# A change to a kernel

A Trainium2 kernel in Tile for eight cores. Each change is traced through the code before it is run; then its result is given, and at the end why.

## The inputs

From the reference program:

~~~python
D_MODEL = 1024
BATCH = 1
SEQ = 1024
DEPTH = 1
N_HEADS_ATTN = 8
HEAD_DIM = 64
D_ATTN = N_HEADS_ATTN * HEAD_DIM
Q_BLOCK = 128
D_SSM = D_MODEL // 2
SSM_GROUP = 16
N_SSM_GROUPS = D_SSM // SSM_GROUP
SSM_STATE = 64
DT_MIN = 1e-3
DT_MAX = 1e-1
N_EXPERT_GROUPS = 4
EXPERTS_PER_GROUP = 8
N_EXPERTS = N_EXPERT_GROUPS * EXPERTS_PER_GROUP
TOP_K = 2
D_EXPERT = D_MODEL // 4
D_IN_PROJ = 3 * D_ATTN + N_HEADS_ATTN + D_SSM + 2 * D_MODEL
EPS = 1e-6
NEG_INF = -1e30
kernel_name = "hybrid_fox_s5_hier_moe_block"
~~~

## The kernel

This version passes the check below. Parts that the changes do not touch are left out, as marked.

~~~python
import concourse.bass as bass
import concourse.tile as tile
from concourse import mybir
BF = mybir.dt.bfloat16
F16 = mybir.dt.float16
F32 = mybir.dt.float32
I32 = mybir.dt.int32
OP = mybir.AluOpType
AF = mybir.ActivationFunctionType
AX = mybir.AxisListType
CORES = ("core_a", "core_b", "hbm")
GROUPS = [list(range(8))]
EPS = 1e-6
CAP = 24
HC = CAP // 2
NS = 4 * CAP
NSL = 8 * NS
MAGIC = 12582912.0
TWO_PI = 6.283185307179586
def input_shard_spec():
    return {
        "ssm_A_re": (None, CORES, None),
        "ssm_A_im": (None, CORES, None),
        "ssm_log_dt": (None, CORES),
        "ssm_B_re": (None, CORES, None, None),
        "ssm_B_im": (None, CORES, None, None),
        "ssm_C_re": (None, CORES, None, None),
        "ssm_C_im": (None, CORES, None, None),
        "ssm_D": (None, CORES),
        "b_forget": (None, CORES),
    }
def bc(ap, axis, n):
    u = ap.unsqueeze(axis)
    shape = list(u.shape)
    shape[axis] = n
    return u.to_broadcast(shape)
def kernel(tc, ins, outs):
    nc = tc.nc
    V, A, G, PE, SY = nc.vector, nc.scalar, nc.gpsimd, nc.tensor, nc.sync
# ... lines 40 to 43 left out
    with es:
        ET = mybir.EngineType
        es.enter_context(tc.manual_schedule(engines={ET.PE, ET.Activation, ET.DVE, ET.SP, ET.Pool}))
        P = es.enter_context(tc.tile_pool(name="persist", bufs=1))
        DR = es.enter_context(tc.tile_pool(name="dram", bufs=1, space=bass.MemoryType.DRAM))
        ps_t = es.enter_context(tc.tile_pool(name="ps_t", bufs=2, space=bass.MemoryType.PSUM))
        ps_m = es.enter_context(tc.tile_pool(name="ps_m", bufs=2, space=bass.MemoryType.PSUM))
        ps_a = es.enter_context(tc.tile_pool(name="ps_a", bufs=2, space=bass.MemoryType.PSUM))
        def sb(pool, shape, dt, name, tag=None):
            return pool.tile(shape, dt, name=name, tag=tag) if tag else pool.tile(shape, dt, name=name)
        def pt(shape, dt=F32, name="pt"):
            return ps_t.tile(shape, dt, tag="t", name=name)
        def pm(shape=(128, 512), name="pm"):
            return ps_m.tile(list(shape), F32, tag="m", name=name)
        def pa(shape=(128, 2, 512), name="pa"):
            return ps_a.tile(list(shape), F32, tag="a", name=name)
        def rsq_ops(o, x, shape, name):
            t = sb(pA, shape, F32, name + "t")
            y = sb(pA, shape, F32, name + "y")
            ops = [
                lambda: V.tensor_scalar(out=t[:].bitcast(I32), in0=x.bitcast(I32), scalar1=1, scalar2=None, op0=OP.logical_shift_right),
                lambda: V.tensor_scalar(out=y[:].bitcast(I32), in0=t[:].bitcast(I32), scalar1=-1.0, scalar2=float(0x5F3759DF), op0=OP.mult, op1=OP.add),
            ]
            for it in range(2):
                ops += [
                    lambda: V.tensor_tensor(out=t[:], in0=y[:], in1=y[:], op=OP.mult),
                    lambda: V.scalar_tensor_tensor(out=t[:], in0=t[:], scalar=0.5, in1=x, op0=OP.mult, op1=OP.mult),
                    lambda it=it: V.scalar_tensor_tensor(out=o if it else y[:], in0=t[:], scalar=1.5, in1=y[:], op0=OP.subtract, op1=OP.mult),
                ]
            return ops
        def weave(*chains):
            chains = [list(c) for c in chains]
            while any(chains):
                for c in chains:
                    if c:
                        c.pop(0)()
        def rsq(o, x, shape, name):
            weave(rsq_ops(o, x, shape, name))
        w_in = ins["w_in"].rearrange("o (k p) n -> p (o k) n", p=128)
        pA_cm = tc.tile_pool(name="phA", bufs=1)
        pA = pA_cm.__enter__()
# ... lines 85 to 89 left out
            def __init__(self, dsts):
                self.cm = tc.collective(replica_groups=GROUPS, shared_outs=[d[:] for d in dsts], sems=len(dsts))
                self.c = self.cm.__enter__()
                self.n = 0
            def send(self, dst, src, **kw):
                sem = self.c.sems[self.n]
                self.n += 1
                inc = self.c.remote_dma_broadcast_einops(dst[:], src[:], remote_sem=sem, **kw)
                self.c.wait_inc(sem, inc, acquire=[dst[:]])
            def close(self):
                self.cm.__exit__(None, None, None)
# ... lines 101 to 110 left out
        are = sb(pA, [128, 4], BF, "are")
# ... lines 112 to 121 left out
        A.dma_start(out=gm[:], in_=ins["norm_mix_g"].rearrange("o (k p) -> p (o k)", p=128))
        A.dma_start(out=ldt[:], in_=ins["ssm_log_dt"][0].partition_broadcast(128))
# ... lines 124 to 171 left out
        G.affine_select(out=idf[:], in_=idf[:], compare_op=OP.not_equal, fill=1.0, base=0, pattern=[[-1, 128]], channel_multiplier=1)
        idb = sb(P, [128, 128], BF, "idb")
        idh = sb(P, [128, 128], F16, "idh")
        G.tensor_copy(out=idb[:], in_=idf[:])
# ... lines 176 to 180 left out
        G.dma_start(out=Cs[:, 0:64], in_=ins["ssm_C_re"].rearrange("o g c n -> (o g c) n"))
        G.dma_start(out=Cs[:, 64:128], in_=ins["ssm_C_im"].rearrange("o g c n -> (o g c) n"))
# ... lines 183 to 185 left out
        G.dma_start(out=dbc[:].rearrange("p g c -> p (g c)"), in_=ins["ssm_D"][0].partition_broadcast(128))
        qA = sb(pA, [67, 1024], F16, "qA")
        kA = sb(pA, [67, 1024], F16, "kA")
        qB = sb(pA, [128, 1024], F16, "qB")
        kB = sb(pA, [128, 1024], F16, "kB")
        Tq = sb(pA, [128, 8, 128], F16, "Tq")
        Tk = sb(pA, [128, 8, 128], F16, "Tk")
        Tc = sb(pA, [128, 8, 67], F16, "Tc")
        one8 = sb(pA, [128, 8], F32, "one8")
        Vt = sb(pA, [128, 8, 64], F16, "Vt")
# ... lines 196 to 200 left out
        A.copy(out=gmf[:], in_=gm[:])
        A.activation(out=dt_[:], in_=ldt[:], func=AF.Exp)
# ... lines 203 to 211 left out
        fl = sb(pA, [128, 8], F32, "fl")
        zph = {}
        def xtile(j, eng):
            tp = pt([128, 8, 128], BF, "tp")
            for k in range(8):
                PE.transpose(tp[:, k, :], xs[j // 2][:, j % 2, k * 128:(k + 1) * 128], idb[:])
            if eng is V:
                V.tensor_copy(out=xTs[:, :, :, j], in_=tp[:])
            else:
                A.copy(out=xTs[:, :, :, j], in_=tp[:])
        def zslot(j):
            if j < 4:
                return 0, j
            return j // 2 - 1, j % 2
        def zhi(j):
            g, m = zslot(j)
            if m == 0:
                zph[g] = pa((128, 4, 256), "zp") if g < 2 else pm((128, 2, 256), "zp2")
            for k in range(8):
                PE.matmul(zph[g][:, m, 0:193], xTs[:, k, :, j], whi[:, k, :], start=(k == 0), stop=False)
        def zlo(j):
            g, m = zslot(j)
            for k in range(8):
                PE.matmul(zph[g][:, m, 0:129], xTs[:, k, :, j], wlo[:, k, :], start=False, stop=(k == 7))
        def zmm(j):
            zhi(j)
            zlo(j)
        GR = ((0, 4), (4, 6), (6, 8))
        def zsq(g):
            a, b = GR[g]
            A.activation(out=sq[:, a:b, :], in_=zph[g][:, 0:b - a, 0:128], func=AF.Square)
        def zuc(g):
            a, b = GR[g]
            A.copy(out=zu[:, a:b, :], in_=zph[g][:, 0:b - a, 129:193])
        def zred(g):
            a, b = GR[g]
            V.tensor_reduce(out=ssqk[:, a:b, :], in_=sq[:, a:b, :].rearrange("p j (a d) -> p j a d", a=2), axis=AX.X, op=OP.add)
# ... lines 249 to 253 left out
        G.tensor_tensor(out=whi[:, :, 129:193], in0=wur[:], in1=bc(gm[:], 2, 64), op=OP.mult)
        V.tensor_tensor(out=wfs[:], in0=wf[:, :, 0], in1=gmf[:], op=OP.mult)
        V.tensor_copy(out=whi[:, :, 128], in_=wfs[:])
# ... lines 257 to 264 left out
        A.activation(out=junk[:], in_=xown[:], func=AF.Square, accum_out=ssn[:])
        link.send(ssa, ssn, repeat="R p f -> S p R f")
        ard = sb(pA, [128, 4], F32, "ard")
        V.tensor_tensor(out=ard[:], in0=are[:], in1=dt_[:], op=OP.mult)
        trn = sb(pA, [128, 4], F32, "trn")
        V.scalar_tensor_tensor(out=trn[:], in0=aim[:], scalar=1.0 / TWO_PI, in1=dt_[:], op0=OP.mult, op1=OP.mult)
        pw = sb(pA, [128, 4, 17], F32, "pw")
        V.tensor_tensor(out=pw[:], in0=bc(ard[:], 2, 17), in1=bc(io17[:], 1, 4), op=OP.mult)
        ph = sb(pA, [128, 4, 17], F32, "ph")
        V.tensor_tensor(out=ph[:], in0=bc(trn[:], 2, 17), in1=bc(io17[:], 1, 4), op=OP.mult)
        f8 = sb(pA, [128, 4], F32, "f8")
        f8r = sb(pA, [128, 4], F32, "f8r")
        V.tensor_scalar(out=f8[:], in0=trn[:], scalar1=8.0, scalar2=None, op0=OP.mult)
        mag = sb(pA, [128, 4, 17], F32, "mag")
        A.activation(out=mag[:], in_=pw[:], func=AF.Exp)
        def trig_args(src, n, name):
            r = sb(pA, [128, 4, n], F32, name + "r", name + "rs")
            q = sb(pA, [128, 4, n], F32, name + "q")
            a = sb(pA, [128, 4, n], F32, name + "a")
            return (r, q, a), [
                lambda: V.tensor_scalar(out=q[:], in0=src, scalar1=MAGIC, scalar2=-MAGIC, op0=OP.add, op1=OP.add),
                lambda: V.tensor_tensor(out=r[:], in0=src, in1=q[:], op=OP.subtract),
                lambda: V.scalar_tensor_tensor(out=a[:], in0=r[:], scalar=-1.0, in1=r[:], op0=OP.mult, op1=OP.min),
            ]
        def trig_act(r, q, a):
            A.activation(out=q[:], in_=r[:], func=AF.Sin, scale=TWO_PI * 0.9999999)
            A.activation(out=a[:], in_=a[:], func=AF.Sin, scale=TWO_PI, bias=hpi[:])
            return q, a
# ... lines 293 to 299 left out
        ph2 = sb(pA, [128, 4, 128], F32, "ph2", "ph2")
        G.tensor_tensor(out=ph2[:], in0=bc(f8[:], 2, 128), in1=bc(io128[:], 1, 4), op=OP.mult)
        sn, cs = trig_act(*tg)
        zlo(0)
        xtile(2, V)
        tw, tw_ops = trig_args(ph2[:], 128, "tw")
        zmm(1)
        xtile(3, A)
        den = sb(pA, [128, 4], F32, "den")
        t4 = sb(pA, [128, 4], F32, "t4")
        weave(tw_ops, [
            lambda: V.tensor_tensor(out=den[:], in0=are[:], in1=are[:], op=OP.mult),
            lambda: V.tensor_tensor(out=t4[:], in0=aim[:], in1=aim[:], op=OP.mult),
# ... lines 313 to 315 left out
        SIN, COS = trig_act(*tw)
        A.preload_act_table_set("natural_log_exp_and_others")
        A.mul(B2[0:64], B2[0:64], -1.0)
        Pr = sb(pA, [128, 4, 17], F32, "Pr")
        Pi = sb(pA, [128, 4, 17], F32, "Pi")
        G.tensor_tensor(out=Pr[:], in0=mag[:], in1=cs[:], op=OP.mult)
        G.tensor_tensor(out=Pi[:], in0=mag[:], in1=sn[:], op=OP.mult)
# ... lines 323 to 327 left out
        wim = sb(pA, [128, 4], F32, "wim")
        G.tensor_scalar(out=a1[:], in0=Pr[:, :, 1], scalar1=-1.0, scalar2=None, op0=OP.add)
        G.tensor_tensor(out=t5[:], in0=Pi[:, :, 1], in1=aim[:], op=OP.mult)
        G.tensor_tensor(out=t6[:], in0=Pi[:, :, 1], in1=are[:], op=OP.mult)
        G.tensor_tensor(out=t4[:], in0=a1[:], in1=are[:], op=OP.mult)
        G.tensor_tensor(out=t7[:], in0=a1[:], in1=aim[:], op=OP.mult)
        G.tensor_tensor(out=t4[:], in0=t4[:], in1=t5[:], op=OP.add)
        G.tensor_tensor(out=t6[:], in0=t6[:], in1=t7[:], op=OP.subtract)
        G.tensor_tensor(out=wre[:], in0=t4[:], in1=den[:], op=OP.mult)
        G.tensor_tensor(out=wim[:], in0=t6[:], in1=den[:], op=OP.mult)
# ... lines 338 to 342 left out
        G.tensor_tensor(out=Er[:], in0=Pr[:, :, 9:17], in1=wreb, op=OP.mult)
        G.tensor_tensor(out=e1[:], in0=Pi[:, :, 9:17], in1=wimb, op=OP.mult)
        G.tensor_tensor(out=Ei[:], in0=Pr[:, :, 9:17], in1=wimb, op=OP.mult)
        G.tensor_tensor(out=e2_[:], in0=Pi[:, :, 9:17], in1=wreb, op=OP.mult)
        G.tensor_tensor(out=Er[:], in0=Er[:], in1=e1[:], op=OP.subtract)
        G.tensor_tensor(out=Ei[:], in0=Ei[:], in1=e2_[:], op=OP.add)
        def cplx(o, r, i, x1, x2, op, n, name):
            ta = sb(pA, [128, 4, n, 16], F32, name, "cxa")
            tb = sb(pA, [128, 4, n, 16], F32, name + "b", "cxb")
            G.tensor_tensor(out=ta[:], in0=bc(r, 3, 16), in1=bc(x1, 2, n), op=OP.mult)
            G.tensor_tensor(out=tb[:], in0=bc(i, 3, 16), in1=bc(x2, 2, n), op=OP.mult)
            G.tensor_tensor(
                out=o.rearrange("p g n c -> p g (n c)"),
                in0=ta[:].rearrange("p g n c -> p g (n c)"),
                in1=tb[:].rearrange("p g n c -> p g (n c)"), op=op)
        tri = sb(P, [128, 128], F32, "tri")
        G.memset(tri[:], 1.0)
        G.affine_select(out=tri[:], in_=tri[:], compare_op=OP.is_gt, fill=0.0, base=0, pattern=[[1, 128]], channel_multiplier=-1)
        G.tensor_copy(out=idh[:], in_=idf[:])
        Bpow = sb(pA, [128, 4, 8, 16], F16, "Bpow")
        cplx(Bpow[:], Er[:], Ei[:], B1[:], B2[:], OP.add, 8, "bt")
        Bsh = sb(pA, [128, 4, 240], F16, "Bsh")
        G.memset(Bsh[:], 0.0)
        G.tensor_copy(out=Bsh[:, :, 112:128], in_=Bpow[:, :, 7, :])
        zmm(2)
        xtile(4, V)
# ... lines 369 to 372 left out
        Cn = sb(pA, [64, 2, 128], BF, "Cn")
        A.copy(out=Cn[:, 0, 0:64], in_=Cs[:, 0:64])
        A.mul(Cn[:, 0, 64:128], Cs[:, 64:128], -1.0)
        A.mul(Cn[:, 1, 0:64], Cs[:, 64:128], -1.0)
        A.mul(Cn[:, 1, 64:128], Cs[:, 0:64], -1.0)
        sel = sb(pA, [128, 8], F32, "sel")
        sel16 = sb(pA, [128, 16], F32, "sel16")
        V.tensor_reduce(out=sel[:], in_=idf[:].rearrange("p (b a) -> p b a", a=16), axis=AX.X, op=OP.add)
        V.tensor_reduce(out=sel16[:], in_=idf[:].rearrange("p (b a) -> p a b", a=16), axis=AX.X, op=OP.add)
        bff = sb(pA, [128, 1], F32, "bff")
        V.tensor_copy(out=bff[:], in_=bf_[:])
        gqk = sb(pA, [128, 64], F32, "gqk")
        V.scalar_tensor_tensor(out=gqk[:], in0=gq[:], scalar=0.125, in1=gk[:], op0=OP.mult, op1=OP.mult)
        msx = sb(pA, [128, 8], F32, "msx")
        emsx = sb(pA, [128, 8], F32, "emsx")
        rstd = sb(pA, [128, 8], F32, "rstd")
        qk = sb(pA, [128, 8, 2, 64], F32, "qk")
        rqk = sb(pA, [128, 8, 2], F32, "rqk")
        def nat(ap):
            return ap.rearrange("p (c j) -> p j c", j=8)
        def qk_stat(a, b):
            hs = slice(a, b)
            return [lambda: V.scalar_tensor_tensor(out=ssqk[:, hs], in0=ssqk[:, hs], scalar=1.0 / 64, in1=bc(emsx[:, hs], 2, 2), op0=OP.mult, op1=OP.add)] + rsq_ops(rqk[:, hs, :], ssqk[:, hs, :], [128, b - a, 2], "rq%d" % a)
        def qk_apply(a, b, gs):
            hs = slice(a, b)
            def kpart(g):
                c, d = GR[g]
                V.tensor_tensor(out=qk[:, c:d, 1], in0=zph[g][:, 0:d - c, 64:128], in1=bc(rqk[:, c:d, 1], 2, 64), op=OP.mult)
                if d == b:
                    A.copy(out=Tk[:, hs, 64:128], in_=qk[:, hs, 1])
            def qpart(g, j):
                V.scalar_tensor_tensor(out=qk[:, j, 0], in0=zph[g][:, j - GR[g][0], 0:64], scalar=rqk[:, j, 0:1], in1=gqk[:], op0=OP.mult, op1=OP.mult)
                if j == b - 1:
                    A.copy(out=Tq[:, hs, 0:64], in_=qk[:, hs, 0])
            return [lambda g=g: kpart(g) for g in gs] + [lambda g=g, j=j: qpart(g, j) for g in gs for j in range(*GR[g])] + [
                lambda: V.tensor_tensor(out=Tk[:, hs, 0:64], in0=qk[:, hs, 1], in1=Tk[:, hs, 64:128], op=OP.subtract),
                lambda: V.tensor_tensor(out=Tq[:, hs, 64:128], in0=qk[:, hs, 0], in1=Tq[:, hs, 0:64], op=OP.subtract),
            ]
        def qk_ka(h, name):
            ka = pt([64, 4, 128], F16, name)
            for j in range(4):
                PE.transpose(ka[:, j, :], Tk[:, 4 * h + j, 64:128], idh[:])
            return ka
        def qk_tqk(h, name):
            t = pm((128, 512), name)[:].bitcast(F16).rearrange("p (a j n) -> p a j n", a=2, j=4)
            for a, src in ((0, Tq), (1, Tk)):
                for j in range(4):
                    PE.transpose(t[:, a, j, :], src[:, 4 * h + j, :], idh[:])
            return t[:, 0], t[:, 1]
        V.tensor_scalar(out=msx[:], in0=ssa[:, :, 0], scalar1=1.0 / 1024, scalar2=EPS, op0=OP.mult, op1=OP.add)
        weave(rsq_ops(rstd[:], msx[:], [128, 8], "rt"), [
            lambda: V.tensor_scalar(out=emsx[:], in0=msx[:], scalar1=EPS, scalar2=None, op0=OP.mult)])
        zmm(4)
        xtile(6, V)
        zred(0)
        Rx = sb(pA, [128, 16, 8], F32, "Rx")
        V.tensor_tensor(out=Rx[:], in0=bc(sel16[:], 2, 8), in1=bc(rstd[:], 1, 16), op=OP.mult)
        xtile(7, A)
        zmm(5)
        cp = pm((128, 2, 128), "cp")
        cpb = cp[:].rearrange("p a n -> p (a n)").bitcast(BF)
        for i in range(2):
            PE.transpose(cpb[:, 64 * i:64 * i + 64], Cn[:, i, :], idb[0:64, 0:64])
        Y12 = sb(pA, [128, 2, 4, 16], F32, "Y12")
        A.copy(out=Y12[:].rearrange("p a g c -> p (a g c)"), in_=cpb[:, 0:128])
        Cpow = sb(pA, [128, 4, 9, 16], F16, "Cpow")
        cplx(Cpow[:], Pr[:, :, 0:9], Pi[:, :, 0:9], Y12[:, 0], Y12[:, 1], OP.add, 9, "ct")
        for k in range(5):
            A.mul(wvg[:, k, :], wvr[:, k, :], gmf[:, k:k + 1])
        rtok = sb(pA, [128, 8], F32, "rtok")
        rtp = pm((128, 8), "rtp")
        PE.matmul(rtp[:], Rx[:].rearrange("p a j -> p (a j)"), sel[:], start=True, stop=True)
        weave(qk_stat(0, 4), [
            lambda: V.tensor_tensor(out=fl[:, 0:4], in0=zph[0][:, :, 128], in1=rstd[:, 0:4], op=OP.mult),
        ] + [lambda k=k: V.tensor_scalar(out=wvg[:, k, :], in0=wvr[:, k, :], scalar1=gmf[:, k:k + 1], scalar2=None, op0=OP.mult) for k in range(5, 8)])
        weave(qk_apply(0, 4, [0]))
        zsq(1)
        zuc(1)
        V.tensor_copy(out=rtok[:], in_=rtp[:])
        zred(1)
        zmm(6)
        btp = pt([128, 4, 128], F16, "btp")
        for g in range(4):
            PE.transpose(btp[:, g, :], Bpow[:, g].rearrange("p j c -> p (j c)"), idh[:])
        V.tensor_tensor(out=fl[:, 4:6], in0=zph[1][:, 0:2, 128], in1=rstd[:, 4:6], op=OP.mult)
        zmm(7)
        zsq(2)
        zuc(2)
        VC = sb(pA, [128, 4, 129], F16, "VC")
        VS = sb(pA, [128, 4, 129], F16, "VS")
        uP = sb(pA, [128, 4, 8, 16], F16, "uP")
        G.tensor_tensor(
            out=uP[:].rearrange("p g j c -> p j g c"),
            in0=zu[:].rearrange("p j (g c) -> p j g c", g=4),
            in1=bc(bc(rstd[:], 2, 4), 3, 16), op=OP.mult)
        mkq = sb(P, [128, 128], BF, "mkq")
        G.memset(mkq[:], 0.0)
        G.affine_select(out=mkq[:], in_=mkq[:], compare_op=OP.is_ge, fill=-1e30, base=0, pattern=[[-1, 128]], channel_multiplier=1)
        mkk = sb(P, [128, 128], BF, "mkk")
        G.memset(mkk[:], 0.0)
        G.affine_select(out=mkk[:], in_=mkk[:], compare_op=OP.is_ge, fill=-1e30, base=0, pattern=[[1, 128]], channel_multiplier=-1)
        dia = sb(pA, [128, 4, 128], F16, "dia")
        G.tensor_tensor(out=dia[:].rearrange("p g (j c) -> p g j c", c=16), in0=bc(idf[:].rearrange("p (j c) -> p j c", c=16), 1, 4), in1=bc(dbc[:], 2, 8), op=OP.mult)
        rho = sb(pA, [128, 4, 128], F32, "rho")
        G.tensor_copy(out=rho[:], in_=bc(mag[:, :, 8], 2, 128))
        G.memset(rho[:, :, 0:1], 0.0)
        G.memset(VC[:, :, 0:1], 0.0)
        G.memset(VS[:, :, 0:1], 0.0)
        fa = sb(pA, [128, 8], F32, "fa")
        V.tensor_tensor(out=fl[:, 6:8], in0=zph[2][:, :, 128], in1=rstd[:, 6:8], op=OP.mult)
        V.tensor_scalar(out=fl[:], in0=fl[:], scalar1=bff[:], scalar2=None, op0=OP.add)
        V.scalar_tensor_tensor(out=fa[:], in0=fl[:], scalar=-1.0, in1=fl[:], op0=OP.mult, op1=OP.min)
        zred(2)
        A.activation(out=fa[:], in_=fa[:], func=AF.Exp)
        A.activation(out=fa[:], in_=fa[:], func=AF.Ln, bias=1.0)
        cc = sb(pA, [128, 8], F32, "cc")
        def vgates(i, vg, ks=range(8)):
            for k in ks:
                PE.matmul(vg, xT[:, k, i * 128:(i + 1) * 128], wvg[:, k, :], start=(k == 0), stop=(k == 7))
        def vgout(i, vg):
            A.activation(out=Tg_s[:, i].rearrange("p a n -> p (a n)"), in_=vg[:, 0:256], func=AF.Tanh, scale=grt[:, i:i + 1])
            V.tensor_scalar(out=Vt[:, i], in0=vg[:, 256:320], scalar1=rtok[:, i:i + 1], scalar2=None, op0=OP.mult)
        Tg_s = sb(P, [128, 8, 2, 128], F16, "Tg_s")
        grt = sb(pA, [128, 8], F32, "grt")
        vg01 = pa(name="vg01")
        vgates(0, vg01[:, 0, 0:320])
        ka0 = qk_ka(0, "ka0")
        tq0, tk0 = qk_tqk(0, "tqk0")
        A.copy(out=nat(kA[0:64, :])[:, 0:4], in_=ka0[:])
        A.copy(out=nat(qA[0:64, :])[:, 0:4], in_=tq0[0:64])
        A.copy(out=nat(kB[:])[:, 0:4], in_=tk0)
        vgates(1, vg01[:, 1, 0:320], range(3))
        cpx = pt((128, 2), F32, "cpx")
        cex = sb(pA, [128, 1], F32, "cex")
        cr = sb(pA, [128, 8], F32, "cr")
        weave(qk_stat(4, 8), [
            lambda: V.tensor_scalar(out=fl[:], in0=fl[:], scalar1=0.0, scalar2=None, op0=OP.min),
            lambda: V.tensor_tensor(out=fa[:], in0=fa[:], in1=fl[:], op=OP.subtract),
            lambda: V.tensor_tensor_scan(out=cc[:], data0=one8[:], data1=fa[:], initial=0.0, op0=OP.mult, op1=OP.add),
        ])
        PE.matmul(cpx[:, 0:1], tri[:], cc[:, 7:8], start=True, stop=True)
        up = pt([128, 4, 128], F16, "up")
        for g in range(4):
            PE.transpose(up[:, g, :], uP[:, g].rearrange("p j c -> p (j c)"), idh[:])
        vgates(1, vg01[:, 1, 0:320], range(3, 8))
        U = sb(pA, [128, 4, 128], F16, "U")
        A.copy(out=U[:], in_=up[:])
        weave(qk_apply(4, 8, [1, 2]), [
            lambda: V.tensor_copy(out=cex[:], in_=cpx[:, 0:1]),
            lambda: V.tensor_scalar(out=cc[:], in0=cc[:], scalar1=cex[:], scalar2=1.0 / 16, op0=OP.add, op1=OP.mult),
            lambda: V.tensor_copy(out=Tc[:, :, 64], in_=cc[:]),
            lambda: V.tensor_tensor(out=cr[:], in0=cc[:], in1=Tc[:, :, 64], op=OP.subtract),
            lambda: V.tensor_copy(out=Tc[:, :, 65], in_=cr[:]),
            lambda: V.tensor_tensor(out=Tc[:, :, 66], in0=cr[:], in1=Tc[:, :, 65], op=OP.subtract),
            lambda: V.tensor_copy(out=nat(qB[:])[:, 0:4], in_=tq0),
            lambda: V.tensor_scalar(out=grt[:], in0=rtok[:], scalar1=0.5, scalar2=None, op0=OP.mult),
        ])
        BT = sb(pA, [128, 4, 128], F16, "BT")
        BT2 = sb(pA, [128, 4, 128], F16, "BT2")
        A.copy(out=BT[:], in_=btp[:])
        A.copy(out=BT2[:, :, 0:64], in_=btp[:, :, 64:128])
        A.mul(BT2[:, :, 64:128], btp[:, :, 0:64], -1.0)
        tcc = pt([67, 8, 128], F16, "tcc")
        for j in range(8):
            PE.transpose(tcc[:, j, :], Tc[:, j, :], idh[:])
        A.copy(out=nat(kA[64:67, :]), in_=tcc[64:67])
        ka1 = qk_ka(1, "ka1")
        tq1, tk1 = qk_tqk(1, "tqk1")
        V.tensor_copy(out=nat(kA[0:64, :])[:, 4:8], in_=ka1[:])
        A.copy(out=nat(qA[0:64, :])[:, 4:8], in_=tq1[0:64])
        V.tensor_copy(out=nat(qB[:])[:, 4:8], in_=tq1)
        A.copy(out=nat(kB[:])[:, 4:8], in_=tk1)
        in1p = pm((128, 4, 128), "in1p")
        for g in range(4):
            PE.matmul(in1p[:, g, :], BT[:, g, :], U[:, g, :], start=True, stop=True)
        in1s = sb(pA, [128, 4, 128], F32, "in1s", "ph2")
        A.copy(out=in1s[:], in_=in1p[:])
        in2p = pt((128, 4, 128), F32, "in2p")
        for g in range(4):
            PE.matmul(in2p[:, g, :], BT2[:, g, :], U[:, g, :], start=True, stop=True)
        in2s = sb(pA, [128, 4, 128], F32, "in2s", "twrs")
        A.copy(out=in2s[:], in_=in2p[:])
        A.preload_act_table_set("exp_and_others")
        vgout(0, vg01[:, 0, 0:320])
        vgout(1, vg01[:, 1, 0:320])
        mx = sb(pA, [128, 8], F32, "mx")
        rs = sb(pA, [128, 8], F32, "rs")
        rl = sb(pA, [128, 8], F32, "rl")
        Pq = [sb(pA, [128, 1024], F16, "Pq%d" % i, "xs%d" % i) for i in range(2)]
        PT = [sb(pA, [128, 8, 128], F16, "PT%d" % i, "xs%d" % (2 + i)) for i in range(2)]
        o_s = sb(P, [128, 8, 64], F16, "o_s")
# ... lines 564 to 566 left out
        def att_lp(i):
            lp = pa(name="lp")
            lpf = lp[:].rearrange("p a b -> p (a b)")
            n = (i + 1) * 128
            qs = slice(i * 128, n)
            for c0 in range(0, n, 512):
                c1 = min(n, c0 + 512)
                last = c1 == n
                PE.matmul(lpf[:, c0:c1], qA[:, qs], kA[:, c0:c1], start=True, stop=False)
                PE.matmul(lpf[:, c0:c1], qB[:, qs], kB[:, c0:c1], start=False, stop=not last)
                if last:
                    PE.matmul(lpf[:, qs], idb[:], mkq[:], start=False, stop=True)
            V.tensor_reduce(out=mx[:, i:i + 1], in_=lpf[:, 0:n], axis=AX.X, op=OP.max, negate=True)
            A.activation(out=Pq[i % 2][:, 0:n], in_=lpf[:, 0:n], func=AF.Exp, bias=mx[:, i:i + 1], accum_out=rs[:, i:i + 1])
        def att_tr(i):
            tp = pt([128, 8, 128], F16, "ptp")
            for j in range(i + 1):
                PE.transpose(tp[:, j, :], Pq[i % 2][:, j * 128:(j + 1) * 128], idh[:])
            if i % 2:
                V.tensor_copy(out=PT[i % 2][:, 0:i + 1], in_=tp[:, 0:i + 1])
            else:
                A.copy(out=PT[i % 2][:, 0:i + 1], in_=tp[:, 0:i + 1])
        def att_pv(i):
            op_ = pm((128, 64), "op_")
            for j in range(i + 1):
                PE.matmul(op_[:], PT[i % 2][:, j, :], Vt[:, j, :], start=(j == 0), stop=(j == i))
            V.reciprocal(out=rl[:, i:i + 1], in_=rs[:, i:i + 1])
            V.tensor_scalar(out=o_s[:, i, :], in0=op_[:], scalar1=rl[:, i:i + 1], scalar2=None, op0=OP.mult)
        def vstep(i):
            vg = pm((128, 320), "vg")
            vgates(i, vg[:])
            vgout(i, vg)
        MT = sb(pA, [128, 4, 128], F16, "MT")
        m12 = sb(pA, [128, 2, 4, 128], F32, "m12", "sq")
        m1, m2 = m12[:, 0], m12[:, 1]
        ys_s = sb(P, [128, 8, 64], F16, "ys_s")
        G.tensor_tensor(out=m1, in0=in1s[:], in1=COS[:], op=OP.mult)
        G.tensor_tensor(out=m2, in0=in2s[:], in1=SIN[:], op=OP.mult)
        G.tensor_tensor(out=m1, in0=m1, in1=m2, op=OP.add)
        Cpow2 = sb(pA, [128, 4, 8, 16], F16, "Cpow2")
        cplx(Cpow2[:], Pr[:, :, 1:9], Pi[:, :, 1:9], Y12[:, 1], Y12[:, 0], OP.subtract, 8, "c2t")
        def ssm_scan():
            V.tensor_tensor_scan(out=m2.rearrange("p g k -> p (g k)"), data0=rho[:].rearrange("p g k -> p (g k)"), data1=m1.rearrange("p g k -> p (g k)"), initial=0.0, op0=OP.mult, op1=OP.add)
            G.tensor_tensor(out=VS[:, :, 1:129], in0=m2, in1=SIN[:], op=OP.mult)
            V.tensor_tensor(out=VC[:, :, 1:129], in0=m2, in1=COS[:], op=OP.mult)
        def ssm_mt():
            mtp = pm((128, 4, 128), "mtp")
            for g in range(4):
                for j in range(8):
                    PE.matmul(mtp[:, g, j * 16:128], Bsh[:, g, 112 - 16 * j:240 - 16 * j], Cpow[:, g, 0:8 - j, :].rearrange("p d c -> p (d c)"), start=(j == 0), stop=False)
                PE.matmul(mtp[:, g, :], idh[:], dia[:, g, :], start=False, stop=True)
            A.copy(out=MT[:], in_=mtp[:])
        def ssm_y():
            yp = pm((128, 4, 128), "yp")
            for g in range(4):
                PE.matmul(yp[:, g, :], U[:, g, :], MT[:, g, :], start=True, stop=False)
                PE.matmul(yp[:, g, :], VC[:, g, 0:128], Cpow[:, g, 1:9, :].rearrange("p d c -> p (d c)"), start=False, stop=False)
                PE.matmul(yp[:, g, :], VS[:, g, 0:128], Cpow2[:, g].rearrange("p d c -> p (d c)"), start=False, stop=True)
            A.copy(out=y0[:], in_=yp[:].rearrange("p g k -> p (g k)"))
        def ssm_g1():
            V.tensor_tensor(out=y1[:], in0=y0[:], in1=y0[:], op=OP.mult)
            V.tensor_scalar(out=y1[:], in0=y1[:], scalar1=0.044715, scalar2=1.0, op0=OP.mult, op1=OP.add)
            V.tensor_tensor(out=y1[:], in0=y1[:], in1=y0[:], op=OP.mult)
            A.activation(out=y1[:], in_=y1[:], func=AF.Tanh, scale=0.7978845608028654)
        def ssm_g2():
            for g in range(4):
                gs = slice(128 * g, 128 * g + 128)
                V.scalar_tensor_tensor(out=ys_s[:, :, 16 * g:16 * g + 16], in0=y1[:, gs].rearrange("p (j c) -> p j c", j=8), scalar=1.0, in1=y0[:, gs].rearrange("p (j c) -> p j c", j=8), op0=OP.add, op1=OP.mult)
            link.send(ys, ys_s, rearrange="R (S a) j c -> S (a j) R c")
        att_lp(0)
        att_lp(1)
        vstep(2)
        att_tr(0)
        att_lp(2)
        ssm_scan()
        vstep(3)
        att_tr(1)
        att_pv(0)
        att_lp(3)
        ssm_mt()
        att_tr(2)
        att_pv(1)
        att_lp(4)
        ssm_y()
        vstep(4)
        att_tr(3)
        att_pv(2)
        att_lp(5)
        ssm_g1()
        vstep(5)
        att_tr(4)
        att_pv(3)
        att_lp(6)
        ssm_g2()
        vstep(6)
        att_tr(5)
        att_pv(4)
        att_lp(7)
        vstep(7)
        link.send(Tg, Tg_s, rearrange="R p S a t -> S p R a t")
        att_tr(6)
        att_pv(5)
        ysf = ys[:].rearrange("p r c -> p (r c)")
        glu = sb(pA, [128, 3, 4, 128], F16, "glu", "whi")
        ysT, ys2T = glu[:, 0], glu[:, 1]
        ys2 = glu[:, 2].rearrange("p k n -> p (k n)")
        t0 = pt([128, 4, 128], F16, "t0")
        for k in range(4):
            PE.transpose(t0[:, k, :], ysf[:, k * 128:(k + 1) * 128], idh[:])
        V.tensor_copy(out=ysT, in_=t0[:])
        att_tr(7)
        att_pv(6)
        glp = pm((128, 512), "glp")
        for k in range(4):
            PE.matmul(glp[:], ysT[:, k, :], wglu[:, k, :], start=(k == 0), stop=(k == 3))
        glt = sb(pA, [128, 512], F32, "glt", "xown")
        A.activation(out=glt[:], in_=glp[:], func=AF.Tanh, scale=0.25)
        att_pv(7)
        link.send(ya, o_s, rearrange="R p S f -> S p R f")
        V.scalar_tensor_tensor(out=ys2, in0=glt[:], scalar=1.0, in1=ysf, op0=OP.add, op1=OP.mult)
        trih = sb(P, [128, 128], F16, "trih")
        G.tensor_copy(out=trih[:], in_=tri[:])
        iocap = sb(P, [128, CAP], F16, "iocap")
        G.iota(iocap[:], pattern=[[1, CAP]], base=0, channel_multiplier=0, allow_small_or_imprecise_dtypes=True)
        hold = DR.tile([1, 64], F16, name="hold")
        SY.dma_start(out=hold[:], in_=ya[0:1, 0, :])
# ... lines 693 to 701 left out
        G.tensor_tensor(out=wrf[:], in0=wr[:], in1=bc(gfT[:], 2, 36), op=OP.mult)
        G.tensor_copy(out=wrc[:, :, 0:36], in_=wrf[:])
        G.tensor_tensor(out=wrc[:, :, 36:72], in0=wrf[:], in1=wrc[:, :, 0:36], op=OP.subtract)
        t1 = pt([128, 4, 128], F16, "t1")
        for k in range(4):
            PE.transpose(t1[:, k, :], ys2[:, k * 128:(k + 1) * 128], idh[:])
        V.tensor_scalar(out=ys2T, in0=t1[:], scalar1=0.25, scalar2=None, op0=OP.mult)
        Tgc = sb(pA, [128, 2, 8, 128], F16, "Tgc", "wvr")
        for a in (1, 0):
            tgp = pm((128, 512), "tgp")[:].bitcast(F16).rearrange("p (r n) -> p r n", r=8)
            for r in range(8):
                PE.transpose(tgp[:, r, :], Tg[:, r, a, :], idh[:])
            A.copy(out=Tgc[:, a], in_=tgp)
        mixS = sb(pA, [128, 8, 128], F16, "mixS", "junk")
        mixA = sb(pA, [128, 8, 128], F16, "mixA", "wlo")
        yaT = sb(pA, [128, 4, 128], F16, "yaT", "wqk")
        yaf = ya[:].rearrange("p r c -> p (r c)")
        pps = pa((128, 8, 128), "pps")
        for c in range(8):
            for k in range(4):
                PE.matmul(pps[:, c, :], wps[:, k, c * 128:(c + 1) * 128], ys2T[:, k, :], start=(k == 0), stop=(k == 3))
        t2 = pt([128, 4, 128], F16, "t2")
        for k in range(4):
            PE.transpose(t2[:, k, :], yaf[:, k * 128:(k + 1) * 128], idh[:])
        V.tensor_copy(out=yaT[:], in_=t2[:])
        V.scalar_tensor_tensor(out=mixS[:], in0=Tgc[:, 1], scalar=1.0, in1=pps[:], op0=OP.add, op1=OP.mult)
        for h in range(2):
            hs = slice(4 * h, 4 * h + 4)
            ppa = pm((128, 4, 128), "ppa")
            for c in range(4):
                for k in range(4):
                    PE.matmul(ppa[:, c, :], wpa[:, k, (4 * h + c) * 128:(4 * h + c + 1) * 128], yaT[:, k, :], start=(k == 0), stop=(k == 3))
            V.scalar_tensor_tensor(out=mixA[:, hs], in0=Tgc[:, 0, hs], scalar=1.0, in1=ppa[:], op0=OP.add, op1=OP.mult)
            V.tensor_tensor(out=mixA[:, hs], in0=mixA[:, hs], in1=mixS[:, hs], op=OP.add)
        xop = [pt((128, 512), F32, "xop%d" % h) for h in range(2)]
        for kh in range(2):
            for h in range(2):
                for k in range(4 * kh, 4 * kh + 4):
                    PE.matmul(xop[h][:], mixA[:, k, :], wout[:, k, h * 512:(h + 1) * 512], start=(k == 0), stop=(k == 7))
        pA_cm.__exit__(None, None, None)
        pC = es.enter_context(tc.tile_pool(name="phC", bufs=1))
        pA = pC
        FIN = [sb(pC, [128, 8, 512], BF, "FIN%d" % i) for i in range(2)]
        YR = [sb(pC, [NS, 8, 512], BF, "YR%d" % i) for i in range(2)]
        XR = [sb(pC, [128, 8, 4, NS], F16, "XR%d" % i) for i in range(2)]
# ... lines 747 to 751 left out
        XH = sb(pC, [128, 8, 128], F16, "XH", "mixS")
        XL = sb(pC, [128, 8, 128], F16, "XL", "mixA")
        xnf = jxx[:, 2:4, :].rearrange("p a n -> p (a n)")
        xn16 = sb(pC, [128, 1024], F16, "xn16")
        xnp = [pm((128, 4, 128), "xnp%d" % h) for h in range(2)]
        r2 = sb(pC, [128, 1], F32, "r2")
        r2s = sb(pC, [128, 1], F32, "r2s")
# ... lines 759 to 765 left out
        G.tensor_tensor(out=xnf, in0=x2[:], in1=gfb[:], op=OP.mult)
        V.tensor_tensor(out=XL[:, 0:4], in0=xnp[0][:], in1=XH[:, 0:4], op=OP.subtract)
        V.tensor_tensor(out=r2s[:], in0=ss2[:, 0:1], in1=ss2[:, 1:2], op=OP.add)
        V.tensor_scalar(out=r2s[:], in0=r2s[:], scalar1=1.0 / 1024, scalar2=EPS, op0=OP.mult, op1=OP.add)
# ... lines 770 to 776 left out
        L = sb(pC, [128, 36], F32, "L")
        L1 = sb(pC, [128, 36], F32, "L1")
        V.scalar_tensor_tensor(out=L1[:], in0=rp[:, 36:72], scalar=r2[:], in1=br[:], op0=OP.mult, op1=OP.add)
        V.scalar_tensor_tensor(out=L[:], in0=rp[:, 0:36], scalar=r2[:], in1=L1[:], op0=OP.mult, op1=OP.add)
        gmx = sb(pC, [128, 1], F32, "gmx")
        V.tensor_reduce(out=gmx[:], in_=L[:, 0:4], axis=AX.X, op=OP.max)
        gn = sb(pC, [128, 4], F32, "gn")
        gn2 = sb(pC, [128, 4], F32, "gn2")
        V.tensor_scalar(out=gn[:], in0=L[:, 0:4], scalar1=gmx[:], scalar2=None, op0=OP.subtract)
        ge = sb(pC, [128, 4], F32, "ge")
        gsum = sb(pC, [128, 1], F32, "gsum")
        A.activation(out=ge[:], in_=gn[:], func=AF.Exp, accum_out=gsum[:])
        V.tensor_scalar(out=gn2[:], in0=gn[:], scalar1=0.0, scalar2=-1e30, op0=OP.not_equal, op1=OP.mult)
        Em = sb(pC, [128, 32], F32, "Em")
        V.tensor_tensor(out=Em[:].rearrange("p (g e) -> p g e", g=4), in0=L[:, 4:36].rearrange("p (g e) -> p g e", g=4), in1=bc(gn2[:], 2, 8), op=OP.add)
        m8 = sb(pC, [128, 8], F32, "m8")
        V.max(out=m8[:], in_=Em[:])
        M = sb(pC, [128, 32], F16, "M")
# ... lines 795 to 811 left out
        XD = [sb(pC, [128, 8, 4, NS], F16, "XD%d" % i) for i in range(2)]
# ... lines 813 to 831 left out
        NT = 8 * CAP
        NB = 8 * HC
# ... lines 834 to 837 left out
        def gate_up(e, kb):
            if kb == 0:
                gus[e] = pa(name="gu")
            gu = gus[e]
            for k in range(4 * kb, 4 * kb + 4):
                rhs = XR[k // 4][:, :, k % 4, e * CAP:(e + 1) * CAP].rearrange("p r (s q) -> p s r q", s=2)
                for a, w in ((0, wg), (1, wu)):
                    for f in range(2):
                        PE.matmul(gu[:, a, f * NT:(f + 1) * NT], w[:, e, k, f * 128:(f + 1) * 128], rhs, start=(k == 0 and f == 0), stop=(k == 7 and f == 1), skip_group_check=True)
        def act_h(e):
            gu = gus[e]
            th = pC.tile([128, 2 * NT], F32, tag="th", name="th", bufs=2)
            A.activation(out=th[:], in_=gu[:, 0, 0:2 * NT], func=AF.Tanh, scale=0.5)
            V.scalar_tensor_tensor(out=th[:], in0=th[:], scalar=1.0, in1=gu[:, 0, 0:2 * NT], op0=OP.add, op1=OP.mult)
            V.tensor_tensor(out=hT[:, e].rearrange("p f t -> p (f t)"), in0=th[:], in1=gu[:, 1, 0:2 * NT], op=OP.mult)
        def down(h, e):
            for s in range(2):
                yq = pm((NB, 512), "yq") if s == 0 else pt((NB, 512), F32, "yq")
                for f in range(2):
                    PE.matmul(yq[:], hT[:, e, f, s * NB:(s + 1) * NB], wd[:, e, f, h * 512:(h + 1) * 512], start=(f == 0), stop=(f == 1))
                if s == 0:
                    V.tensor_copy(out=Yb[h][:, 2 * e + s, :], in_=yq[:])
                else:
                    A.copy(out=Yb[h][:, 2 * e + s, :], in_=yq[:])
        def ret(h):
            link.send(YR[h], Yb[h], rearrange="R (S s) b n -> S (b s) R n")
# ... lines 864 to 869 left out
        PW = sb(pC, [128, 32, CAP], F16, "PW")
        V.tensor_tensor(out=PW[:], in0=Pm[:], in1=bc(Wh[:], 2, CAP), op=OP.mult)
        QT = sb(pC, [NS, 8, 128], F16, "QT")
# ... lines 873 to 899 left out
~~~

## The check

Each version is built for the chip and then run in the instruction-level simulator with its race detector on. The run must end, and the outputs must be finite and agree with the reference within bounds. A version can fail by a data race, a semaphore race, a deadlock, NaN or inf, wrong values, a read of memory that it has not written, or a refusal by the build. The simulator fills memory that was never written with NaN and refuses most reads of bytes that still belong to an earlier tile. Tile gives a tile its slot at its first write; tiles of one tag take their slots in the order in which the code first writes them, while other ready work may be reordered; a deadlock over slots is found when the kernel is built.

## Change 1, to the kernel above

~~~diff
--- before.py
+++ after.py
@@ -393,7 +393,7 @@
         def qk_stat(a, b):
             hs = slice(a, b)
             return [lambda: V.scalar_tensor_tensor(out=ssqk[:, hs], in0=ssqk[:, hs], scalar=1.0 / 64, in1=bc(emsx[:, hs], 2, 2), op0=OP.mult, op1=OP.add)] + rsq_ops(rqk[:, hs, :], ssqk[:, hs, :], [128, b - a, 2], "rq%d" % a)
-        def qk_apply(a, b, gs):
+        def qk_apply(a, b, gs, mid=lambda: None):
             hs = slice(a, b)
             def kpart(g):
                 c, d = GR[g]
@@ -403,6 +403,7 @@
             def qpart(g, j):
                 V.scalar_tensor_tensor(out=qk[:, j, 0], in0=zph[g][:, j - GR[g][0], 0:64], scalar=rqk[:, j, 0:1], in1=gqk[:], op0=OP.mult, op1=OP.mult)
                 if j == b - 1:
+                    mid()
                     A.copy(out=Tq[:, hs, 0:64], in_=qk[:, hs, 0])
             return [lambda g=g: kpart(g) for g in gs] + [lambda g=g, j=j: qpart(g, j) for g in gs for j in range(*GR[g])] + [
                 lambda: V.tensor_tensor(out=Tk[:, hs, 0:64], in0=qk[:, hs, 1], in1=Tk[:, hs, 64:128], op=OP.subtract),
@@ -446,16 +447,15 @@
             lambda: V.tensor_tensor(out=fl[:, 0:4], in0=zph[0][:, :, 128], in1=rstd[:, 0:4], op=OP.mult),
         ] + [lambda k=k: V.tensor_scalar(out=wvg[:, k, :], in0=wvr[:, k, :], scalar1=gmf[:, k:k + 1], scalar2=None, op0=OP.mult) for k in range(5, 8)])
         weave(qk_apply(0, 4, [0]))
+        V.tensor_tensor(out=fl[:, 4:6], in0=zph[1][:, 0:2, 128], in1=rstd[:, 4:6], op=OP.mult)
         zsq(1)
         zuc(1)
         V.tensor_copy(out=rtok[:], in_=rtp[:])
         zred(1)
         zmm(6)
-        btp = pt([128, 4, 128], F16, "btp")
-        for g in range(4):
-            PE.transpose(btp[:, g, :], Bpow[:, g].rearrange("p j c -> p (j c)"), idh[:])
-        V.tensor_tensor(out=fl[:, 4:6], in0=zph[1][:, 0:2, 128], in1=rstd[:, 4:6], op=OP.mult)
         zmm(7)
+        fa = sb(pA, [128, 8], F32, "fa")
+        V.tensor_tensor(out=fl[:, 6:8], in0=zph[2][:, :, 128], in1=rstd[:, 6:8], op=OP.mult)
         zsq(2)
         zuc(2)
         VC = sb(pA, [128, 4, 129], F16, "VC")
@@ -478,8 +478,6 @@
         G.memset(rho[:, :, 0:1], 0.0)
         G.memset(VC[:, :, 0:1], 0.0)
         G.memset(VS[:, :, 0:1], 0.0)
-        fa = sb(pA, [128, 8], F32, "fa")
-        V.tensor_tensor(out=fl[:, 6:8], in0=zph[2][:, :, 128], in1=rstd[:, 6:8], op=OP.mult)
         V.tensor_scalar(out=fl[:], in0=fl[:], scalar1=bff[:], scalar2=None, op0=OP.add)
         V.scalar_tensor_tensor(out=fa[:], in0=fl[:], scalar=-1.0, in1=fl[:], op0=OP.mult, op1=OP.min)
         zred(2)
@@ -490,71 +488,67 @@
             for k in ks:
                 PE.matmul(vg, xT[:, k, i * 128:(i + 1) * 128], wvg[:, k, :], start=(k == 0), stop=(k == 7))
         def vgout(i, vg):
+            V.tensor_scalar(out=Vt[:, i], in0=vg[:, 256:320], scalar1=rtok[:, i:i + 1], scalar2=None, op0=OP.mult)
             A.activation(out=Tg_s[:, i].rearrange("p a n -> p (a n)"), in_=vg[:, 0:256], func=AF.Tanh, scale=grt[:, i:i + 1])
-            V.tensor_scalar(out=Vt[:, i], in0=vg[:, 256:320], scalar1=rtok[:, i:i + 1], scalar2=None, op0=OP.mult)
         Tg_s = sb(P, [128, 8, 2, 128], F16, "Tg_s")
         grt = sb(pA, [128, 8], F32, "grt")
+        V.tensor_scalar(out=grt[:], in0=rtok[:], scalar1=0.5, scalar2=None, op0=OP.mult)
+        A.preload_act_table_set("exp_and_others")
         vg01 = pa(name="vg01")
-        vgates(0, vg01[:, 0, 0:320])
+        vg0, vg1 = vg01[:, 0, 0:320], vg01[:, 1, 0:320]
+        vgates(0, vg0)
         ka0 = qk_ka(0, "ka0")
         tq0, tk0 = qk_tqk(0, "tqk0")
-        A.copy(out=nat(kA[0:64, :])[:, 0:4], in_=ka0[:])
-        A.copy(out=nat(qA[0:64, :])[:, 0:4], in_=tq0[0:64])
-        A.copy(out=nat(kB[:])[:, 0:4], in_=tk0)
-        vgates(1, vg01[:, 1, 0:320], range(3))
+        vgates(1, vg1, range(3))
         cpx = pt((128, 2), F32, "cpx")
         cex = sb(pA, [128, 1], F32, "cex")
         cr = sb(pA, [128, 8], F32, "cr")
+        A.copy(out=nat(kA[0:64, :])[:, 0:4], in_=ka0[:])
+        def skip():
+            pass
         weave(qk_stat(4, 8), [
             lambda: V.tensor_scalar(out=fl[:], in0=fl[:], scalar1=0.0, scalar2=None, op0=OP.min),
             lambda: V.tensor_tensor(out=fa[:], in0=fa[:], in1=fl[:], op=OP.subtract),
             lambda: V.tensor_tensor_scan(out=cc[:], data0=one8[:], data1=fa[:], initial=0.0, op0=OP.mult, op1=OP.add),
-        ])
-        PE.matmul(cpx[:, 0:1], tri[:], cc[:, 7:8], start=True, stop=True)
-        up = pt([128, 4, 128], F16, "up")
-        for g in range(4):
-            PE.transpose(up[:, g, :], uP[:, g].rearrange("p j c -> p (j c)"), idh[:])
-        vgates(1, vg01[:, 1, 0:320], range(3, 8))
-        U = sb(pA, [128, 4, 128], F16, "U")
-        A.copy(out=U[:], in_=up[:])
-        weave(qk_apply(4, 8, [1, 2]), [
+            lambda: PE.matmul(cpx[:, 0:1], tri[:], cc[:, 7:8], start=True, stop=True),
+            skip,
             lambda: V.tensor_copy(out=cex[:], in_=cpx[:, 0:1]),
             lambda: V.tensor_scalar(out=cc[:], in0=cc[:], scalar1=cex[:], scalar2=1.0 / 16, op0=OP.add, op1=OP.mult),
             lambda: V.tensor_copy(out=Tc[:, :, 64], in_=cc[:]),
             lambda: V.tensor_tensor(out=cr[:], in0=cc[:], in1=Tc[:, :, 64], op=OP.subtract),
             lambda: V.tensor_copy(out=Tc[:, :, 65], in_=cr[:]),
             lambda: V.tensor_tensor(out=Tc[:, :, 66], in0=cr[:], in1=Tc[:, :, 65], op=OP.subtract),
-            lambda: V.tensor_copy(out=nat(qB[:])[:, 0:4], in_=tq0),
-            lambda: V.tensor_scalar(out=grt[:], in0=rtok[:], scalar1=0.5, scalar2=None, op0=OP.mult),
         ])
-        BT = sb(pA, [128, 4, 128], F16, "BT")
-        BT2 = sb(pA, [128, 4, 128], F16, "BT2")
-        A.copy(out=BT[:], in_=btp[:])
-        A.copy(out=BT2[:, :, 0:64], in_=btp[:, :, 64:128])
-        A.mul(BT2[:, :, 64:128], btp[:, :, 0:64], -1.0)
+        vgates(1, vg1, range(3, 8))
+        vgout(0, vg0)
+        weave(qk_apply(4, 8, [1, 2], lambda: A.copy(out=nat(qA[0:64, :])[:, 0:4], in_=tq0[0:64])))
+        vgout(1, vg1)
         tcc = pt([67, 8, 128], F16, "tcc")
         for j in range(8):
             PE.transpose(tcc[:, j, :], Tc[:, j, :], idh[:])
         A.copy(out=nat(kA[64:67, :]), in_=tcc[64:67])
         ka1 = qk_ka(1, "ka1")
-        tq1, tk1 = qk_tqk(1, "tqk1")
+        V.tensor_copy(out=nat(qB[:])[:, 0:4], in_=tq0)
+        A.copy(out=nat(kB[:])[:, 0:4], in_=tk0)
+        t1 = pm((128, 256), "tq1")
+        tq1 = t1[:].bitcast(F16).rearrange("p (j n) -> p j n", j=4)
+        for j in range(4):
+            PE.transpose(tq1[:, j, :], Tq[:, 4 + j, :], idh[:])
+        t2 = pm((128, 256), "tk1")
+        tk1 = t2[:].bitcast(F16).rearrange("p (j n) -> p j n", j=4)
+        for j in range(4):
+            PE.transpose(tk1[:, j, :], Tk[:, 4 + j, :], idh[:])
         V.tensor_copy(out=nat(kA[0:64, :])[:, 4:8], in_=ka1[:])
         A.copy(out=nat(qA[0:64, :])[:, 4:8], in_=tq1[0:64])
-        V.tensor_copy(out=nat(qB[:])[:, 4:8], in_=tq1)
-        A.copy(out=nat(kB[:])[:, 4:8], in_=tk1)
-        in1p = pm((128, 4, 128), "in1p")
+        A.copy(out=nat(qB[:])[:, 4:8], in_=tq1)
+        V.tensor_copy(out=nat(kB[:])[:, 4:8], in_=tk1)
+        up = pt([128, 4, 128], F16, "up")
         for g in range(4):
-            PE.matmul(in1p[:, g, :], BT[:, g, :], U[:, g, :], start=True, stop=True)
-        in1s = sb(pA, [128, 4, 128], F32, "in1s", "ph2")
-        A.copy(out=in1s[:], in_=in1p[:])
-        in2p = pt((128, 4, 128), F32, "in2p")
-        for g in range(4):
-            PE.matmul(in2p[:, g, :], BT2[:, g, :], U[:, g, :], start=True, stop=True)
-        in2s = sb(pA, [128, 4, 128], F32, "in2s", "twrs")
-        A.copy(out=in2s[:], in_=in2p[:])
-        A.preload_act_table_set("exp_and_others")
-        vgout(0, vg01[:, 0, 0:320])
-        vgout(1, vg01[:, 1, 0:320])
+            PE.transpose(up[:, g, :], uP[:, g].rearrange("p j c -> p (j c)"), idh[:])
+        BT = sb(pA, [128, 4, 128], F16, "BT")
+        BT2 = sb(pA, [128, 4, 128], F16, "BT2")
+        U = sb(pA, [128, 4, 128], F16, "U")
+        V.tensor_copy(out=U[:], in_=up[:])
         mx = sb(pA, [128, 8], F32, "mx")
         rs = sb(pA, [128, 8], F32, "rs")
         rl = sb(pA, [128, 8], F32, "rl")
@@ -600,9 +594,6 @@
         m12 = sb(pA, [128, 2, 4, 128], F32, "m12", "sq")
         m1, m2 = m12[:, 0], m12[:, 1]
         ys_s = sb(P, [128, 8, 64], F16, "ys_s")
-        G.tensor_tensor(out=m1, in0=in1s[:], in1=COS[:], op=OP.mult)
-        G.tensor_tensor(out=m2, in0=in2s[:], in1=SIN[:], op=OP.mult)
-        G.tensor_tensor(out=m1, in0=m1, in1=m2, op=OP.add)
         Cpow2 = sb(pA, [128, 4, 8, 16], F16, "Cpow2")
         cplx(Cpow2[:], Pr[:, :, 1:9], Pi[:, :, 1:9], Y12[:, 1], Y12[:, 0], OP.subtract, 8, "c2t")
         def ssm_scan():
@@ -633,38 +624,69 @@
                 gs = slice(128 * g, 128 * g + 128)
                 V.scalar_tensor_tensor(out=ys_s[:, :, 16 * g:16 * g + 16], in0=y1[:, gs].rearrange("p (j c) -> p j c", j=8), scalar=1.0, in1=y0[:, gs].rearrange("p (j c) -> p j c", j=8), op0=OP.add, op1=OP.mult)
             link.send(ys, ys_s, rearrange="R (S a) j c -> S (a j) R c")
+        vgs = {}
+        def vg_mm(i):
+            vgs[i] = pm((128, 320), "vg")
+            vgates(i, vgs[i][:])
+        def vg_out(i):
+            vgout(i, vgs[i][:])
         att_lp(0)
         att_lp(1)
-        vstep(2)
+        btp = pt([128, 4, 128], F16, "btp")
+        for g in range(4):
+            PE.transpose(btp[:, g, :], Bpow[:, g].rearrange("p j c -> p (j c)"), idh[:])
+        A.copy(out=BT[:], in_=btp[:])
+        A.copy(out=BT2[:, :, 0:64], in_=btp[:, :, 64:128])
+        A.mul(BT2[:, :, 64:128], btp[:, :, 0:64], -1.0)
+        vg_mm(2)
         att_tr(0)
+        vg_out(2)
+        in1p = pm((128, 4, 128), "in1p")
+        for g in range(4):
+            PE.matmul(in1p[:, g, :], BT[:, g, :], U[:, g, :], start=True, stop=True)
+        in1s = sb(pA, [128, 4, 128], F32, "in1s", "ph2")
+        A.copy(out=in1s[:], in_=in1p[:])
+        in2p = pt((128, 4, 128), F32, "in2p")
+        for g in range(4):
+            PE.matmul(in2p[:, g, :], BT2[:, g, :], U[:, g, :], start=True, stop=True)
+        in2s = sb(pA, [128, 4, 128], F32, "in2s", "twrs")
+        V.tensor_copy(out=in2s[:], in_=in2p[:])
+        G.tensor_tensor(out=m1, in0=in1s[:], in1=COS[:], op=OP.mult)
+        G.tensor_tensor(out=m2, in0=in2s[:], in1=SIN[:], op=OP.mult)
+        G.tensor_tensor(out=m1, in0=m1, in1=m2, op=OP.add)
         att_lp(2)
-        ssm_scan()
-        vstep(3)
+        vg_mm(3)
         att_tr(1)
+        vg_out(3)
         att_pv(0)
         att_lp(3)
-        ssm_mt()
+        vg_mm(4)
         att_tr(2)
+        vg_out(4)
+        ssm_scan()
         att_pv(1)
         att_lp(4)
-        ssm_y()
-        vstep(4)
+        ssm_mt()
         att_tr(3)
         att_pv(2)
         att_lp(5)
+        ssm_y()
+        vg_mm(5)
+        att_tr(4)
         ssm_g1()
-        vstep(5)
-        att_tr(4)
+        vg_out(5)
         att_pv(3)
         att_lp(6)
+        vg_mm(6)
+        att_tr(5)
         ssm_g2()
-        vstep(6)
-        att_tr(5)
+        vg_out(6)
         att_pv(4)
         att_lp(7)
-        vstep(7)
+        vg_mm(7)
+        att_tr(6)
+        vg_out(7)
         link.send(Tg, Tg_s, rearrange="R p S a t -> S p R a t")
-        att_tr(6)
         att_pv(5)
         ysf = ys[:].rearrange("p r c -> p (r c)")
         glu = sb(pA, [128, 3, 4, 128], F16, "glu", "whi")
~~~

### Trace

1. Inventory, in diff order.
- `qk_apply` gains `mid`, called in `qpart` when `j == b - 1`.
- `fl[:, 4:6]` and `fl[:, 6:8]` move ahead of `zsq(1)` and `zsq(2)`; `fa` is created earlier; `btp` leaves this place.
- `vgout` issues its `Vt` op before its Tanh. `grt`, the exp table preload and `vgout(0)`/`vgout(1)` move up.
- The `cpx` matmul and the `cc`/`Tc` chain enter the `qk_stat(4, 8)` weave, with a `skip`.
- `tqk1` splits into two "m" tiles, `t1` and `t2`. `up`/`U` move after them; the `U`, `qB`, `kB` and `in2s` copies trade engines in places.
- `btp`, `BT`, `BT2`, `in1p`, `in2p` and the three `m1`/`m2` G ops move into the attention sequence. `vstep` becomes `vg_mm` + `vg_out`, and the SSM steps shift.
- `att_tr(6)` moves before the `Tg` send.

2. Moved `fl` reads. Are columns 128 of `zph[1]` and `zph[2]` complete? `zslot(4)=(1,0)` and `zslot(5)=(1,1)`; `zmm(4)` and `zmm(5)` stand before `qk_apply(0, 4, [0])`. For group 2, `zmm(6)` and `zmm(7)` precede the new line. `rstd` comes from the weave above `zmm(4)`. The bias line `V.tensor_scalar(out=fl[:], ... scalar1=bff[:]` still follows all three slices. `fa` is written only after that. Every byte has its writer first.

3. The weave. `qk_stat(4, 8)` has 1 + 2 + 6 = 9 entries, the second chain 11. Trip 1: ssqk, then fl min. Trip 3: an rsq op, then the scan into `cc`. Trip 4: an rsq op, then `PE.matmul(cpx...)` reading `cc[:, 7:8]`. Trip 5: an rsq op, then `skip`, which returns without an instruction. Trip 6: the `cex` copy. Trip 7: `cc` is overwritten in place. Could that overwrite outrun the matmul's read of `cc`? `cex` depends on the matmul's output and precedes it on V; Tile also records the write-after-read. Trips 10 and 11 write `Tc` 65 and 66 after chain one has emptied. The PE matmul waits only on V work emitted earlier, so this is not a cycle.

4. Tag "t", two slots. First-write order is now: ka0, cpx, tcc, ka1, up, btp, ptp0, in2p, ptp1, ptp2, and so on. It is enough here that a tile has its last access emitted before the second tile after it is first written.
- tcc needs ka0: `A.copy(... in_=ka0[:])` stands before the weave.
- ka1 needs cpx: `cpx` was read in trip 6.
- up needs tcc: the `kA[64:67]` copy precedes.
- btp needs ka1: the V copy into `kA[0:64]` precedes `up`.
- ptp0 needs up: `V.tensor_copy(out=U[:]...` precedes `att_lp(0)`.
- in2p needs btp: three A ops, all before `vg_mm(2)`.
- ptp1 needs ptp0: the A copy in `att_tr(0)`. ptp2 needs in2p: the V copy to `in2s`.
At the tail: ptp6, t0, ptp7; ptp7 needs ptp6, copied in `att_tr(6)`. With each engine in written order, every wait points backwards.

5. Tag "m", two slots. Order: cp, rtp, zp2, tqk0, t1, t2, vg2, in1p, vg3, op0, vg4, op1, mtp, op2, yp, vg5, op3, vg6, op4, vg7, op5.
- tqk0 needs rtp: the `rtok` copy is before `zmm(6)`.
- t1 needs zp2: its last readers are the `kpart`/`qpart` of `qk_apply(4, 8, [1, 2])`, before `tcc`.
- t2 needs tqk0, the dangerous one, because tq0 and tk0 are now read late. `mid` reads `tq0[0:64]` inside the second weave; `qB` from `tq0` and `kB` from `tk0` stand after `ka1` and before `t1`. All three are emitted before t2's first transpose.
- vg2 needs t1, and in1p needs t2: the four copies of `tq1`/`tk1` precede `up`.
- vg3 needs vg2: `vg_out(2)` is before in1p. op0 needs in1p: the A copy to `in1s`. vg4 needs vg3: `vg_out(3)` precedes `att_pv(0)`.
- mtp needs vg4: `vg_out(4)`. yp needs mtp: the `MT` copy. vg5 needs op2, read in `att_pv(2)`. op3 needs yp: the `y0` copy. vg6 needs vg5, vg7 needs vg6: `vg_out(5)` and `vg_out(6)` come first.
No forward wait is present.

6. Tag "a". vg01 needs zp of group 0, last read in `qk_apply(0, 4, [0])`. lp0 needs group 1, last read in the second weave. lp1 needs vg01: both `vgout` calls are done. This closes in the same way.

7. Split accumulation in vg1. `vgates(1, vg1, range(3))` carries `start` at k = 0; k = 3..7 follow after `cpx`. Does another start clear that bank's written bits? The Trainium skill's PSUM page limits `first_mm` to the output's 2 KiB bank. vg0 is bank 0 of vg01, vg1 bank 1, cpx and tqk0 other pools. Only vg1 writes its bank in between, so the sum continues.

8. Shapes. `pm((128, 256), "tq1")` is 1024 bytes per partition; bitcast to F16 gives 512 elements, viewed as j = 4, n = 128. Transpose outputs match F16 inputs. `nat(...)[:, 4:8]` is [.., 4, 128], equal to `tq1` and `tk1`. The new V operands are PSUM reads with SBUF F16 writes, one tensor input each; no G op gained a PSUM operand.

9. Attention data. Natural column order is c*8 + j, so even `att_lp(0)` needs both halves of qA, kA, qB and kB plus rows 64:67. j = 0..3 of qA come by `mid`; does `mid` run exactly once? With b = 8, `qpart(2, 7)` is the only match; the earlier call with b = 4 uses the empty default, before tq0 exists. The remaining pieces are written above `att_lp(0)`. The unseen rows of qA and the zeros of Tc are untouched by the change.

10. Buffers by parity. PT[0]: tr0, pv0, tr2, pv2, tr4, pv4, tr6. With the moved `att_tr(6)`, pv4 still comes first. PT[1]: tr1, pv1, tr3, pv3, tr5, pv5. Pq: tr0 before lp2, tr5 before lp7. Vt[i] before `att_pv(i)`: vg_out(2) to vg_out(7) each come before their pv.

11. SSM chain. BT and BT2 precede in1p and in2p; U was written before `att_lp(0)`. `in1s`, `in2s` reuse tags "ph2" and "twrs", whose old tiles are read in the early trig code. m12 reuses "sq", last read by `zred(2)`. G now runs the `Cpow2` products before `m1`; those take Pr, Pi, Y12 and not m12. `ssm_scan` follows the G add by two attention steps; MT, VC, VS, Cpow2 exist before `ssm_y`; `ssm_g1` follows `y0`.

12. Tables and sends. In the printed lines after the moved preload, ACT does copies, Mul, Tanh and Exp; the Ln of `fa` is before it. The Trainium skill lists tanh in `exp_and_others`, with copy in every set. `grt` now follows `rtok` directly on V, before any `vgout`. Sends remain ssa, ys, Tg, ya, so `c.sems[self.n]` pairs as before; `Tg` goes after `vg_out(7)`.

13. Weighing. No slot, ordering or value fault appeared in the printed lines. The riskiest new access is the late read of tq0/tk0 against t2's slot; it is closed by `A.copy(out=nat(kB[:])[:, 0:4], in_=tk0)` standing before `t1 = pm(...)`. The forecast is a pass; the residue is a slot deadlock hidden by unseen lines.

Verdict before the run: it passes the check (chance of passing: 88 in 100).

### Result

The version passed the check.

## Why change 1 passed

A near version deadlocked:

~~~text
concourse.bass_interp.DeadlockException: Deadlock detected!
Tile vg1_702 (needed by I-703, InstMatmult from kernel.py::489) is waiting for a slot of tag 'm' of pool 'ps_m' (bufs=2); all of that tag's slots are held by tqk0_693, zp2_611.
If the tiles on a line above must be live at the same time, raise bufs= for their tag or give some of them another tag.
Core 0, ins I-704, InstMatmult from kernel.py::489 deadlocked waiting for instruction I-703, InstMatmult from kernel.py::489 to start in instruction I-704
Core 0, ins I-705, InstMatmult from kernel.py::489 deadlocked waiting for instruction I-704, InstMatmult from kernel.py::489 to start in instruction I-705
[cut]
~~~

From that version to this one:

~~~diff
--- before.py
+++ after.py
@@ -495,10 +495,10 @@
         V.tensor_scalar(out=grt[:], in0=rtok[:], scalar1=0.5, scalar2=None, op0=OP.mult)
         A.preload_act_table_set("exp_and_others")
-        vg0 = pa((128, 320), "vg0")
-        vgates(0, vg0[:])
+        vg01 = pa(name="vg01")
+        vg0, vg1 = vg01[:, 0, 0:320], vg01[:, 1, 0:320]
+        vgates(0, vg0)
         ka0 = qk_ka(0, "ka0")
         tq0, tk0 = qk_tqk(0, "tqk0")
-        vg1 = pm((128, 320), "vg1")
-        vgates(1, vg1[:], range(3))
+        vgates(1, vg1, range(3))
         cpx = pt((128, 2), F32, "cpx")
         cex = sb(pA, [128, 1], F32, "cex")
@@ -520,8 +520,8 @@
             lambda: V.tensor_tensor(out=Tc[:, :, 66], in0=cr[:], in1=Tc[:, :, 65], op=OP.subtract),
         ])
-        vgates(1, vg1[:], range(3, 8))
-        vgout(0, vg0[:])
+        vgates(1, vg1, range(3, 8))
+        vgout(0, vg0)
         weave(qk_apply(4, 8, [1, 2], lambda: A.copy(out=nat(qA[0:64, :])[:, 0:4], in_=tq0[0:64])))
-        vgout(1, vg1[:])
+        vgout(1, vg1)
         tcc = pt([67, 8, 128], F16, "tcc")
         for j in range(8):
~~~

The riskiest place is the tile that `vgates(1, vg1, range(3))` writes before `zp2` is done. Here `vg01 = pa(name="vg01")` keeps it right: `vg1` is `vg01[:, 1, 0:320]`, so tag "m" gains no tile at this point. The slot `vg01` takes held group 0's `zp`, whose last printed readers stand in `qk_apply(0, 4, [0])`, earlier in the code.

The near version wrote `vg1 = pm((128, 320), "vg1")`. Its message names `vg1_702` waiting on tag 'm', both slots held by `tqk0_693` and `zp2_611`. `zp2` is released only after `qk_apply(4, 8, [1, 2])` reads it. On V that follows the weave holding `V.tensor_copy(out=cex[:], in_=cpx[:, 0:1])`, which needs the `cpx` matmul, and on PE that matmul is written behind the stalled first `vgates(1, ...)`. The message names the slot and its two holders; the loop through `cpx` and `cex` is likely, read from the code. `tqk0` could not free its slot either, since its readers come later still.

The deciding rule is from the message and the settled slot rule: a tile takes its slot at first write, among two slots of its tag. Tile found it while building, so no program reached a chip.

The trace in hindsight. Steps 5 and 6 decided it: "t1 needs zp2" and "vg01 needs zp of group 0". Step 13 named the `tq0`/`tk0` reads against `t2` as riskiest; the near version's run shows the first `vgates(1, ...)` before `zp2` is free is a deadlock when its tile is in "m".

False: step 3, "waits only on V work": the `cpx` matmul also reads `tri`, written on G. Step 5, "the four copies of `tq1`/`tk1`": three copies read them (`qA` and `qB` from `tq1`, `kB` from `tk1`), and the fourth copy there reads `ka1`; all three stand before `up`, so the conclusion of step 5 holds. Step 8, "SBUF F16 writes": `V.tensor_copy(out=in2s[:]...` writes F32. Step 12, "`grt` now follows `rtok` directly on V": five V instructions stand between (`zred(1)`, the `fl[:, 6:8]` product, the `fl` bias, the `fa` minimum, `zred(2)`).

Step 6 leans on left-out lines for group 0's other readers, step 11 for the early trig code. The pass settles the slot-deadlock doubt.

To carry over. When a change starts a PSUM tile earlier, count its tag's slots at that first write, and check that the release of the holder does not need PE work written behind that write.
